# A change to a kernel

A Trainium2 kernel in raw Bass. Each change is traced through the code before it is run; then its result is given, and at the end why.

## The inputs

From the reference program:

~~~python
D_MODEL = 1024
BATCH = 1
SEQ = 1024
DEPTH = 1
SSD_HEADS = 8
SSD_HEAD_DIM = 64
SSD_INNER = SSD_HEADS * SSD_HEAD_DIM
SSD_GROUPS = 2
SSD_STATE = 128
SSD_CONV = 4
SSD_CHUNK = 128
SSD_XBC = SSD_INNER + 2 * SSD_GROUPS * SSD_STATE
DT_MIN = 0.001
DT_MAX = 0.1
MLA_HEADS = 8
MLA_NOPE = 64
MLA_ROPE = 32
MLA_QK = MLA_NOPE + MLA_ROPE
MLA_V = 64
MLA_Q_RANK = 256
MLA_KV_RANK = 128
MLA_INNER = MLA_HEADS * MLA_V
ROPE_THETA = 10000.0
ATTN_BLOCK = 128
MAX_POS_OFFSET = 4096
D_MIX = SSD_INNER + MLA_INNER
IN_SPLITS = (SSD_INNER, SSD_XBC, SSD_HEADS, MLA_Q_RANK, MLA_KV_RANK, MLA_ROPE)
D_IN_PROJ = sum(IN_SPLITS)
MOE_GROUPS = 4
MOE_EXPERTS_PER_GROUP = 8
MOE_EXPERTS = MOE_GROUPS * MOE_EXPERTS_PER_GROUP
MOE_TOP_K = 2
MOE_FF = 256
N_MOD = 6
EPS = 1e-6
kernel_name = "hymba_ssd_mla_hmoe_block"
~~~

The reference program's inputs, by name, type and shape:

~~~text
x: float32 [1, 1024, 1024]
c: float32 [1, 1024]
positions: int32 [1, 1024]
ada_w: float32 [1, 1024, 6144]
ada_b: float32 [1, 6144]
pre_norm_mix: float32 [1, 1024]
post_norm_mix: float32 [1, 1024]
pre_norm_ffn: float32 [1, 1024]
post_norm_ffn: float32 [1, 1024]
w_in: float32 [1, 1024, 1960]
conv_w: float32 [1, 4, 1024]
conv_b: float32 [1, 1024]
dt_bias: float32 [1, 8]
a_log: float32 [1, 8]
d_skip: float32 [1, 8]
ssd_norm: float32 [1, 512]
q_norm: float32 [1, 256]
w_uq: float32 [1, 256, 8, 96]
kv_norm: float32 [1, 128]
w_ukv: float32 [1, 128, 8, 128]
mla_out_norm: float32 [1, 512]
w_out: float32 [1, 1024, 1024]
w_group_router: float32 [1, 1024, 4]
b_group_router: float32 [1, 4]
w_expert_router: float32 [1, 1024, 32]
b_expert_router: float32 [1, 4, 8]
w_gate: float32 [1, 32, 1024, 256]
w_up: float32 [1, 32, 1024, 256]
w_down: float32 [1, 32, 256, 1024]
~~~

## The kernel

This version passes the check below. Parts that the changes do not touch are left out, as marked.

~~~python
import math
from contextlib import ExitStack
import numpy as np
import concourse.bass as bass
from concourse import mybir
F32 = mybir.dt.float32
BF16 = mybir.dt.bfloat16
I32 = mybir.dt.int32
ALU = mybir.AluOpType
ACT = mybir.ActivationFunctionType
AX_X = mybir.AxisListType.X
P = 128
EPS = 1e-6
ROPE_THETA = 10000.0
NEG = -1.0e30
# ... lines 16 to 18 left out
def hybrid_block(nc, x, c, positions, ada_w, ada_b, pre_norm_mix, post_norm_mix, pre_norm_ffn,
# ... lines 20 to 22 left out
    _, T, D = x.shape
    NT = T // P
    KC = D // P
# ... lines 26 to 38 left out
    HR = ROPE // 2
    QC = RQ // P
    REST = H + RQ + RKV + ROPE
    NG, EPG = b_expert_router.shape[1:]
    E = NG * EPG
# ... lines 44 to 46 left out
    HALF = 512
# ... lines 48 to 50 left out
    with ctx:
        def sem(name):
            return ctx.enter_context(nc.semaphore(name))
        at = [(nc.sbuf_base + 31) // 32 * 32]
        def keep(name, shape, dt=F32):
            n = int(np.prod(shape[1:])) * (2 if dt == BF16 else 4)
            t = nc.alloc_sbuf_tensor_at(name, shape, dt, offset=at[0])
            at[0] += (n + 31) // 32 * 32
            return t
        ident = keep("ident", [P, P])
        ones = keep("ones", [P, P])
        tri = keep("tri", [P, P])
        tri_lt = keep("tri_lt", [P, P])
        iota_row = keep("iota_row", [P, P])
# ... lines 65 to 68 left out
        A2 = keep("A2", [P, D])
        B2 = keep("B2", [P, D])
# ... lines 71 to 77 left out
        FRONT = at[0]
# ... lines 79 to 98 left out
        rstd = keep("rstd", [P, 8, NT])
        modc = keep("modc", [P, 2 * KC])
        b1_col = keep("b1_col", [P, 2, KC])
        rb_row = keep("rb_row", [P, NG + E])
# ... lines 103 to 105 left out
        HT = P // 2
        RING = 6
        NTILE = (E + 2 * T // HT) // 2
# ... lines 109 to 115 stand in the diff
        tok_id = keep("tok_id", [P, NT])
        REGION = at[0]
        def place(name, off, shape, dt=F32):
            return nc.alloc_sbuf_tensor_at(name, shape, dt, offset=REGION + off)
        W_IN_B = KC * w_in.shape[2] * 4
        R_A = 0
# ... lines 122 to 124 left out
        R_U = R_Z + NT * IN_SSD * 4
        LAT = REST - H
        R_S = R_U + NT * LAT * 4
# ... lines 128 to 174 left out
        h2_T = place("h2_T", R_A + 81920, [P, KC, P])
        cat = big("cat", R_A + 86016)
        cat_T = [place(f"cat_T{i}", o, [P, KC, P]) for i, o in enumerate((R_A + 90112, R_S))]
        h2 = [big(f"h2_{i}", R_U + 4096 * i) for i in range(2)]
        x2 = [big(f"x2_{i}", R_S + 4096 * (i + 1)) for i in range(2)]
        y_sc = big("y_sc", R_S + 12288)
        h2_rows = nc.dram_tensor("h2_rows", [T, D], F32).ap()
# ... lines 182 to 218 stand in the diff
        SLOT = (2 * KC + 4 * FC) * FF // UNIT
        ring = place("ring", R_A, [P, (R_END + 4096) // (4 * UNIT), UNIT])
        slots = [ring[:, o // (4 * UNIT):o // (4 * UNIT) + SLOT, :].rearrange("p a b -> p (a b)") for o in W_OFF]
# ... lines 222 to 235 left out
        PE_TILES = (1, 3, 5, 7)
        x2_all = place("x2_all", R_A + 88064, [P, NT, D])
        w_diag = place("w_diag", R_A + 120832, [P, 2 * len(PE_TILES), P])
        PS = ctx.enter_context(nc.psum_tensor("PS", [P, 8, HALF], F32))
        BANK = [PS[:, i, :] for i in range(8)]
# ... lines 241 to 245 left out
        NAMES = """c_loaded small_loaded masks_made x_loaded0 x_loaded1 x_loaded2 x_loaded3 x_loaded4 x_loaded5 x_loaded6 x_loaded7
# ... lines 247 to 250 left out
            w_up_loaded kpe_step kpe_spread cn_done cT_done cT_read rope_step kn_done kn_act kn_dve qn_done qn_act qn_dve
# ... lines 252 to 265 stand in the diff
            consts_read kpe_step kpe_spread cn_done cT_done cT_read rope_step kn_done kn_act kn_dve qn_done qn_act qn_dve
            kpeT_done kpe_act kpe_dve kpe_copied pad_zeroed qpe_done qpeT_done qpe_act qpe_dve v_done v_read w_up_loaded trig_done c_sq_done angle_done""".split()
        S.update({new: S[old] for new, old in zip(LATE, EARLY, strict=False)})
        assert len(LATE) <= len(EARLY)
# ... lines 270 to 338 left out
            def link(ins):
                pool_steps[0] += 1
                ins.then_inc(S["pool_step"], 1)
                pool.wait_ge(S["pool_step"], pool_steps[0])
# ... lines 343 to 447 left out
        def _(dve):
# ... lines 449 to 453 left out
            def link(ins):
                dve.wait_ge(S["dve_step"], mark(ins))
# ... lines 456 to 463 left out
            def ada_chunk(n):
# ... lines 465 to 467 left out
                if k == 0:
                    if part:
                        dve.wait_ge(S["mod_summed"], 4 * part - 3)
                    ins = dve.tensor_scalar(acc[:, :], buf[:, :], c_act[:, 0:1], None, ALU.mult)
                else:
                    ins = dve.scalar_tensor_tensor(acc[:, :], buf[:, :], c_act[:, k:k + 1], acc[:, :],
# ... lines 474 to 677 left out
        QUAD = NT // 2
# ... lines 679 to 690 left out
        with nc.Block() as block:
# ... lines 692 to 705 left out
                def link(ins):
                    pool_steps[0] += 1
                    ins.then_inc(S["pool_step"], 1)
                    pool.wait_ge(S["pool_step"], pool_steps[0])
# ... lines 710 to 791 left out
            def _(dve):
# ... lines 793 to 850 left out
                for st in range(UNITS + 5):
# ... lines 852 to 862 left out
                    for q in range(GROUPS):
# ... lines 864 to 869 left out
                        if st == last_unit(q) + 5:
                            p, t0 = q // 2, (1 - q % 2) * QUAD
# ... lines 872 to 1010 left out
        EB = NG
        ROUND = float(2 ** 23)
        STEPS = 23
        def gather(pool, n):
            pool.indirect_dma_start(x_g[n % 2][:, :], None, h2_rows,
                                    bass.IndirectOffsetOnAxis(ap=idx_i[:, n:n + 1], axis=0),
                                    bounds_check=T - 1, oob_is_err=False).then_inc(S[f"xg_loaded{n % 2}"], 16)
# ... lines 1018 to 1025 left out
        def tile(t):
            return 0 <= t < NT
        with nc.Block() as block:
            @block.sync
            def _(sp):
# ... lines 1031 to 1043 stand in the diff
                    sp.wait_ge(S["h2_done"], t + 1)
                    sp.dma_start(h2_rows[t * P:(t + 1) * P, :], h2[t % 2][:, :]).then_inc(S[f"h2_stored{t % 2}"], 16)
                    if t + 2 < NT:
                        load_x(t + 2)
                    if t == NT - 3:
                        sp.wait_ge(S["ssd_y"], NT)
                        load_expert(sp, 0, 0)
                        sp.wait_ge(S["cat_done"], NT)
                        load_expert(sp, 1, 1)
                        load_expert(sp, 2, 2)
                    if t == NT - 2:
                        sp.wait_ge(S["catT_done"], NT)
                        sp.wait_ge(S["yo_done"], NT - 1)
# ... lines 1057 to 1096 left out
            def _(pool):
# ... lines 1098 to 1111 left out
                def gated_y(ch):
# ... lines 1113 to 1115 left out
                    pool.tensor_tensor(y, y, xsk[ch % 2][:, :], ALU.add).then_inc(S["ssd_ysum"], 1)
                    pool.wait_ge(S["ssd_ysum"], ch + 1)
                    pool.tensor_tensor(zs[:, ch, :], y, zs[:, ch, :], ALU.mult).then_inc(S["ssd_y"], 1)
                for t in range(-3, NT):
# ... lines 1120 to 1124 left out
                        decayed(t + 3)
                    if tile(t + 2):
# ... lines 1127 to 1132 stand in the diff
                    pool.wait_ge(S[f"h2_stored{u}"], 16 * NT // 2)
# ... lines 1134 to 1136 left out
                def scatter(n):
# ... lines 1138 to 1140 left out
                    pool.indirect_dma_start(y_rows, bass.IndirectOffsetOnAxis(ap=dst_i[:, n:n + 1], axis=0),
                                            y_e[b][:, :], None,
                                            bounds_check=2 * T - 1, oob_is_err=False).then_inc(S[f"ye_stored{b}"], 16)
# ... lines 1144 to 1155 left out
                pool.sem_inc(S["moe_stored"], 1)
# ... lines 1157 to 1159 left out
            def _(pe):
# ... lines 1161 to 1205 left out
                def diagonal(ch):
                    pe.wait_ge(S["ssd_xd"], ch + 1)
                    if ch:
                        pe.wait_ge(S["ssd_offr"], ch)
# ... lines 1210 to 1214 left out
                                         xd[ch % 2][:, h * HD:(h + 1) * HD], start=True, stop=True)
# ... lines 1216 to 1221 stand in the diff
                    if t >= 3:
                        pe.wait_ge(S["lg_read"], t - 2)
                    for k in range(KC):
                        last = pe.transpose(BANK[4 + k // 4][:, k % 4 * P:(k % 4 + 1) * P], cat[:, k::KC], ident[:, :])
                    last.then_inc(S["catT_done"], 1)
                def project(t, m0, m1):
                    for m in range(m0, m1):
                        j, k = m // KC, m % KC
                        if m == 0:
                            pe.wait_ge(S["catT_act"], t + 1)
                            pe.wait_ge(S["catT_dve"], t + 1)
# ... lines 1233 to 1236 left out
                        last = pe.matmul(BANK[6 + j], cat_T[t % 2][:, k, :],
# ... lines 1238 to 1251 stand in the diff
                    pe.wait_ge(S["h2T_dve"], t + 1)
                    for k in range(KC):
                        last = pe.matmul(BANK[4][:, 0:NG + E], h2_T[:, k, :], w_r[:, k, :], start=(k == 0), stop=(k == KC - 1))
                    last.then_inc(S["lg_done"], 1)
                for t in range(-3, NT):
                    if tile(t + 2):
                        diagonal(t + 2)
# ... lines 1259 to 1298 stand in the diff
                        pe.wait_ge(S[f"xg_loaded{n % 2}"], 16 * (n // 2 + 1))
                    for k in range(KC // 2) if lower else range(KC // 2, KC):
                        last = pe.transpose(BANK[k // 4][:, k % 4 * P:(k % 4 + 1) * P], x_g[n % 2][:, k::KC], ident[:, :])
# ... lines 1302 to 1372 left out
            def _(act):
# ... lines 1374 to 1397 left out
                def cat_half(t):
# ... lines 1399 to 1403 left out
                    last.then_inc(S["catT_act"], 1)
                def out_square(t):
                    act.wait_ge(S["yo_done"], t + 1)
                    act.wait_ge(S["y_sq_done"], min(2 * (t + 2), 2 * NT))
# ... lines 1408 to 1411 left out
                def x2_square(t):
                    act.wait_ge(S["x2_done"], t + 1)
                    act.wait_ge(S["yo_sq"], t + 1)
                    act.wait_ge(S["y_sq_done"], min(2 * (t + 3), 2 * NT))
                    act.activation(junk[:, :], x2[t % 2][:, :], ACT.Square, scale=D ** -0.5,
# ... lines 1417 to 1422 stand in the diff
                        .then_inc(S["h2T_act"], 1)
                for t in range(-3, NT):
                    if tile(t):
# ... lines 1426 to 1431 stand in the diff
                        y_squares(t + 2)
# ... lines 1433 to 1440 left out
                        cat_half(t + 2)
# ... lines 1442 to 1450 stand in the diff
                    if n >= 2:
                        act.wait_ge(S["gu_done"], n - 1)
                    act.activation(xg_T[b][:, 0:KC // 2, :], BANK[0].rearrange("p (k n) -> p k n", n=P), ACT.Copy)\
                        .then_inc(S["tx_act"], 1)
# ... lines 1455 to 1469 left out
                def nearer(n, w, need):
# ... lines 1471 to 1474 left out
                    act.activation(near_gu[:, 0, :], w[:, 0 * KC * FF:1 * KC * FF], ACT.Copy).then_inc(S["near_gu_act"], 1)
                def nearer_down(n, w):
                    if n:
                        act.wait_ge(S["dn_done"], n)
                    act.activation(near_dn[0][:, :], w[:, 2 * KC * FF + 0 * D:2 * KC * FF + 1 * D], ACT.Copy).then_inc(S["near_dn_act"], 1)
                def run(lo, hi):
# ... lines 1481 to 1489 stand in the diff
                        silu(n)
                        if n + 1 < hi:
                            tx(n + 1)
# ... lines 1493 to 1514 left out
            def _(dve):
                def link(ins):
                    step_dve[0] += 1
                    ins.then_inc(S["dve_step"], 1)
                    dve.wait_ge(S["dve_step"], step_dve[0])
# ... lines 1520 to 1563 left out
                def state_of(ch):
                    dve.wait_ge(S["ssd_state"], ch + 1)
                    if ch:
                        dve.wait_ge(S["ssd_prevd"], ch)
                        dve.wait_ge(S["ssd_off"], ch)
                        ins = dve.tensor_tensor(state[:, :], BANK[0], state_d[:, :], ALU.add)
                    else:
                        ins = dve.tensor_copy(state[:, :], BANK[0])
                    ins.then_inc(S["ssd_prev"], 1)
                def y_diag(ch):
                    y = y_part[ch % 2][:, :]
                    dve.wait_ge(S["ssd_diag"], ch + 1)
                    if ch:
                        dve.wait_ge(S["ssd_offr"], ch)
                        ins = dve.tensor_tensor(y, BANK[3], y, ALU.add)
                    else:
                        ins = dve.tensor_copy(y, BANK[3])
# ... lines 1581 to 1588 left out
                def cat_half(t):
                    dve.wait_ge(S["catT_done"], t + 1)
                    if t >= 2:
                        dve.wait_ge(S["yo_done"], t - 1)
                    dve.tensor_tensor(cat_T[t % 2][:, KC // 2:, :], BANK[5].rearrange("p (k n) -> p k n", n=P),
                                      cat_gain[:, KC // 2:].unsqueeze(2).to_broadcast([P, KC // 2, P]), ALU.mult)\
                        .then_inc(S["catT_dve"], 1)
                def scaled_out(t):
                    dve.wait_ge(S["rstd_yo"], t + 1)
# ... lines 1598 to 1600 left out
                def x2_of(t):
                    dve.wait_ge(S["y_out"], t + 1)
                    dve.wait_ge(S[f"x_res_loaded{t % 2}"], 16 * (t // 2 + 1))
                    dve.tensor_tensor(x2[t % 2][:, :], y_sc[:, :], x2[t % 2][:, :], ALU.add).then_inc(S["x2_done"], 1)
                def h2_of(t):
# ... lines 1606 to 1616 stand in the diff
                        dve.wait_ge(S["lg_done"], t)
                    dve.tensor_copy(h2_T[:, KC // 2:, :], BANK[5].rearrange("p (k n) -> p k n", n=P))\
# ... lines 1619 to 1625 stand in the diff
                    if tile(t + 3):
# ... lines 1627 to 1644 stand in the diff
                        masked(t + 3, 0)
# ... lines 1646 to 1650 left out
                        y_off(t + 3)
# ... lines 1652 to 1740 stand in the diff
                link(dve.tensor_reduce(off_f, off_hit, AX_X, ALU.add))
# ... lines 1742 to 1748 stand in the diff
                    if n >= 2:
                        dve.wait_ge(S["gu_done"], n - 1)
                    dve.tensor_copy(xg_T[b][:, KC // 2:, :], BANK[1].rearrange("p (k n) -> p k n", n=P)).then_inc(S["tx_dve"], 1)
# ... lines 1752 to 1779 left out
                def run(lo, hi):
# ... lines 1781 to 1789 stand in the diff
                        gated(n)
                        th(n)
                        if n + 1 < hi:
                            tx(n + 1)
# ... lines 1794 to 1801 left out
                last.then_inc(S["w_diag"], 1)
# ... lines 1803 to 1822 left out
def kernel(**inputs):
# ... lines 1824 to 1833 left out
    shape = inputs["x"].shape
# ... lines 1835 to 1838 left out
~~~

## The check

Each version is built for the chip and then run in the instruction-level simulator with its race detector on. The run must end, and the outputs must be finite and agree with the reference within bounds. A version can fail by a data race, a semaphore race, a deadlock, NaN or inf, wrong values, a read of memory that it has not written, or a refusal by the build. The simulator fills memory that was never written with NaN and refuses most reads of bytes that still belong to an earlier tile.

## Change 1, to the kernel above

~~~diff
--- before.py
+++ after.py
@@ -109,7 +109,7 @@
         assert 2 * NTILE <= P
         idx_i = keep("idx_i", [P, NTILE], I32)
         dst_i = keep("dst_i", [P, NTILE], I32)
-        slot_i = keep("slot_i", [P, 2, NT], I32)
+        v_tab = keep("v_tab", [P, 2, NT])
         wts = keep("wts", [P, 2, NT])
         free_i = keep("free_i", [P, E], I32)
         pair_i = keep("pair_i", [P, 2], I32)
@@ -182,37 +182,32 @@
         y_rows = nc.dram_tensor("y_rows", [2 * T, D], F32).ap()
         x2_rows = nc.dram_tensor("x2_rows", [T, D], F32).ap()
         w_r = place("w_r", SLIM + 14 * 256, [P, KC, NG + E])
-        logits = nc.alloc_sbuf_tensor_at("logits", [P, NT, NG + E], F32, offset=FRONT)
+        LANE = HT
+        front = lambda name, off, shape: nc.alloc_sbuf_tensor_at(name, shape, F32, offset=FRONT + off)
+        logits = front("logits", 0, [P, NT, NG + E])
+        both = front("both", 1152, [P, NT, E])
+        before = front("before", 2176, [P, NT, E])
+        lm, cand = (front(f"lm{i}", 3200 + 128 * i, [P, E]) for i in range(2))
+        g_max, m1, m2 = (front(f"top{i}", 3584 + 32 * i, [P, NT]) for i in range(3))
+        code = front("code", 3680, [P, 1])
+        g_code, g_mask = (front(f"g_code{i}", 3712 + 32 * i, [P, NG]) for i in range(2))
+        rev = front("rev", 3776, [P, E])
+        rank, high, lane = (front(f"rank{i}", 3904 + 64 * i, [P, 2, NT]) for i in range(3))
+        g_ex = front("g_ex", 4096, [P, NT, NG])
+        g_sum, e2, den = (front(f"den{i}", 4224 + 32 * i, [P, NT]) for i in range(3))
         R_RT = R_A + 161792
         R_XG = R_RT + 16384
-        rt = [place(f"rt{i}", R_RT + 1024 * i, [P, NT, E]) for i in range(7)]
-        oh1, oh2, lm, cand, both, rank, lm2 = (t[:, :, :] for t in rt)
-        before = place("before", R_RT + 7168, [P, NT + 1, E])[:, :, :]
-        row_oh = place("row_oh", R_XG, [P, 2 * NT, P], BF16)[:, :, :]
-        col_oh = place("col_oh", R_RT + 8320, [P, 2 * NT, 2, NTILE], BF16)[:, :, :, :]
-        MISC = R_RT + 14976
-        upto = place("upto", MISC, [P, E])[:, :]
-        off_row, off_hit = (place(f"off_row{i}", MISC + 128 + 128 * i, [P, E])[:, :] for i in range(2))
-        he_f, off_f, half_p = (place(f"he{i}", MISC + 512 + 32 * i, [P, 1])[:, :] for i in range(3))
-        RS_ = R_RT + 10368
+        lane_oh = place("lane_oh", R_S + 16384, [P, 2, NT, LANE])
+        picked = place("picked", R_S + 20480, [P, 2, NT, E])
+        prod = place("prod", R_S + 22528, [P, 2, NT, E])
+        half_oh = place("half_oh", R_S + 12288, [P, 2, NT, 2 * NTILE])
+        late = lambda name, i, shape: place(name, R_S + 4096 + 128 * i, shape)
+        n_half, base_t, zero32, incl, upto, off_row, off_hit = (late(f"late{i}", i, [P, E])[:, :] for i in range(7))
+        he_f, off_f = (late(f"he{i}", 7 + i, [P, 1])[:, :] for i in range(2))
+        base_j, half_j = (late(f"base_j{i}", 9 + i, [P, 2, NT]) for i in range(2))
+        put_f = place("put_f", R_S + 4096 + 128 * 11, [P, 2, NTILE])
         HID_BANK = (4, 7)
         assert FF == FC * P and FC == len(HID_BANK)
-        tiny = lambda name, i, shape, dt=F32: place(name, RS_ + 128 * i, shape, dt)
-        g_max, m1, m2, mn = (tiny(f"tiny{i}", i, [P, NT])[:, :] for i in range(4))
-        g_eq, g_cand, g_oh, g_ex = (tiny(f"tinyg{i}", 4 + i, [P, NT, NG])[:, :, :] for i in range(4))
-        g_sum, e2, den = (tiny(f"tinys{i}", 8 + i, [P, NT])[:, :] for i in range(3))
-        n_half, base_t, zero32 = (tiny(f"tinyc{i}", 11 + i, [P, E])[:, :] for i in range(3))
-        incl = place("incl", MISC + 384, [P, E])[:, :]
-        slot_f = tiny("slot_f", 18, [P, 2, NT])[:, :, :]
-        col_i = tiny("col_i", 19, [P, 2, NT], I32)[:, :, :]
-        row_i = tiny("row_i", 20, [P, 2, NT], I32)[:, :, :]
-        col_f = tiny("col_f", 21, [P, 2, NT])[:, :, :]
-        row_f = tiny("row_f", 22, [P, 2, NT])[:, :, :]
-        put_f = place("put_f", RS_ + 128 * 26, [P, 2, NTILE])
-        place_p = tiny("place_p", 30, [P, 2])[:, :]
-        place_t = tiny("place_t", 31, [P, NT])[:, :]
-        assert 2 * P <= 256
-        which = place("which", RS_ + 128 * 32, [P, NT, NTILE], BF16)[:, :, :]
         W_OFF = [R_A + 32768, R_A + 57344, R_A + 112640, R_A + 88064, R_A, R_A + 137216]
         assert len(W_OFF) == RING and all(o % 32 == 0 for o in W_OFF) and E * 4 == 128
         UNIT = 8
@@ -252,14 +247,15 @@
             kpeT_done kpe_act kpe_dve kpe_copied pad_zeroed qpe_done qpeT_done qpe_act qpe_dve v_done v_read
             qk_done max_done exp_done pT_done pT_dve pT_act pv_done inv_done o_copied oT_done o_read dt_pos dt_exp a_exp adt_done cums_done cums_read cums_exp ssd_xT ssd_cb ssd_rows
             ssd_diag ssd_off ssd_state ssd_cbm ssd_arg ssd_xd ssd_xsk ssd_m ssd_y1 ssd_prev ssd_b ssd_exp
-            ssd_xds ssd_prevd ssd_y ssd_offr rstd_y rstd_yo rstd_x2 w_out_loaded ssd_ysum y_sq_done cat_done catT_done catT_act catT_dve yo_done
+            ssd_xds ssd_prevd ssd_y ssd_offr b2_T b2_act b2_dve w_out_loaded ssd_ysum y_sq_done cat_done catT_done catT_act catT_dve yo_done
             yo_sq y_out x_res_loaded0 x_res_loaded1 x2_done x2_sq h2_half h2_done h2_stored0 h2_stored1 h2T_done
             h2T_act h2T_dve lg_done lg_read w_r_loaded router_exp rt_both ranks_done slots_done idx_done
             idx_read route_act w_loaded0 w_loaded1 w_loaded2 w_loaded3 w_loaded4 w_loaded5 pool_step dve_step""".split()
         S = {n: sem(n) for n in NAMES}
         LATE = """tx_done tx_act tx_dve gu_done silu_done hid_done th_done th_read dn_done ye_act ye_dve ye_stored0
             ye_stored1 w_ready w_here tx_half x2_stored0 x2_stored1 x2_back near_gu_act near_gu_dve near_dn_act near_dn_dve pair_step pairs_made xg_loaded0 xg_loaded1 ya_scaled ysum_done ysum_sq o_scaled o_done o_stored yg_loaded0 yg_loaded1 yg_loaded2
-            yg_loaded3 yg_loaded4 yg_loaded5 yg_loaded6 yg_loaded7 moe_stored w_diag ysum_pe""".split()
+            yg_loaded3 yg_loaded4 yg_loaded5 yg_loaded6 yg_loaded7 moe_stored w_diag ysum_pe
+            rstd_y rstd_yo rstd_x2 c_done c_read a2_T wr_ready rank_early rev_made""".split()
         EARLY = """x_loaded0 x_loaded1 win_x_loaded0 win_rest_loaded ada_loaded0 ada_loaded1 ada_loaded2 ada_row_loaded
             c_ready ada_step acc_ready mod1_ready mod_rows_ready mod_summed sq_done xn_done xT_done hT_act
             hT_dve unit_done unit_act unit_dve z_done z_read rest_done rest_read conv_done conv_silu consts_T
@@ -1031,13 +1027,14 @@
                 def load_x(t):
                     if t >= 2:
                         sp.wait_ge(S["h2_half"], t - 1)
+                        sp.wait_ge(S["h2T_done"], t - 1)
                         sp.wait_ge(S[f"x2_stored{t % 2}"], 16 * (t // 2))
                     sp.dma_start(x2[t % 2][:, :], x[0, t * P:(t + 1) * P, :]).then_inc(S[f"x_res_loaded{t % 2}"], 16)
+                sp.dma_start(w_r[:, :, 0:NG], w_group_router[0].rearrange("(p k) n -> p k n", k=KC)).then_inc(S["w_r_loaded"], 16)
+                sp.dma_start(w_r[:, :, NG:], w_expert_router[0].rearrange("(p k) n -> p k n", k=KC)).then_inc(S["w_r_loaded"], 16)
                 sp.dma_start(w_out_sb[:, :, :], w_out[0].rearrange("(p k) n -> p k n", k=KC)).then_inc(S["w_out_loaded"], 16)
                 load_x(0)
                 load_x(1)
-                sp.dma_start(w_r[:, :, 0:NG], w_group_router[0].rearrange("(p k) n -> p k n", k=KC)).then_inc(S["w_r_loaded"], 16)
-                sp.dma_start(w_r[:, :, NG:], w_expert_router[0].rearrange("(p k) n -> p k n", k=KC)).then_inc(S["w_r_loaded"], 16)
                 for t in range(NT):
                     sp.wait_ge(S["x2_done"], t + 1)
                     sp.dma_start(x2_rows[t * P:(t + 1) * P, :], x2[t % 2][:, :]).then_inc(S[f"x2_stored{t % 2}"], 16)
@@ -1127,6 +1124,9 @@
                         inverse_root(pool, 3, t + 2, S["y_sq_done"], 2 * (t + 3), 2, "rstd_y")
                     if tile(t):
                         inverse_root(pool, 6, t, S["x2_sq"], t + 1, 1, "rstd_x2")
+                    if t == NT - 1:
+                        pool.wait_ge(S["h2_half"], NT)
+                        pool.tensor_tensor(h2[t % 2][:, :], h2[t % 2][:, :], B2[:, :], ALU.add).then_inc(S["h2_done"], 1)
                     if 0 < t + 3 < NT - 1:
                         carried(t + 3)
                 for u in range(2):
@@ -1216,6 +1216,8 @@
                     last.then_inc(S["ssd_diag"], 1)
                 def cat_T_of(t):
                     pe.wait_ge(S["cat_done"], t + 1)
+                    if t == 0:
+                        pe.wait_ge(S["wr_ready"], 1)
                     if t:
                         pe.wait_ge(S["catT_act"], t)
                         pe.wait_ge(S["catT_dve"], t)
@@ -1238,14 +1240,25 @@
                                          w_out_sb[:, k, j * HALF:(j + 1) * HALF], start=(k == 0), stop=(k == KC - 1))
                         if m == 2 * KC - 1:
                             last.then_inc(S["yo_done"], 1)
+                def row_T(v, done):
+                    for k in range(KC):
+                        last = pe.transpose(BANK[4 + k // 4][:, k % 4 * P:(k % 4 + 1) * P], v[:, k::KC], ident[:, :])
+                    last.then_inc(S[done], 1)
+                def router_row():
+                    pe.wait_ge(S["b2_act"], 1)
+                    pe.wait_ge(S["b2_dve"], 1)
+                    pe.wait_ge(S["w_r_loaded"], 32)
+                    for k in range(KC):
+                        last = pe.matmul(BANK[4][:, 0:NG + E], h2_T[:, k, :], w_r[:, k, :], start=(k == 0), stop=(k == KC - 1))
+                    last.then_inc(S["c_done"], 1)
                 def h2_T_of(t):
-                    pe.wait_ge(S["h2_done"], t + 1)
+                    pe.wait_ge(S["x2_done"], t + 1)
                     pe.wait_ge(S["catT_act"], min(t + 3, NT))
                     pe.wait_ge(S["catT_dve"], min(t + 3, NT))
                     if t:
                         pe.wait_ge(S["lg_read"], t)
                     for k in range(KC):
-                        last = pe.transpose(BANK[4 + k // 4][:, k % 4 * P:(k % 4 + 1) * P], h2[t % 2][:, k::KC], ident[:, :])
+                        last = pe.transpose(BANK[4 + k // 4][:, k % 4 * P:(k % 4 + 1) * P], x2[t % 2][:, k::KC], ident[:, :])
                     last.then_inc(S["h2T_done"], 1)
                 def route(t):
                     pe.wait_ge(S["h2T_act"], t + 1)
@@ -1259,40 +1272,57 @@
                     if tile(t + 3):
                         turned(t + 3)
                         decay_rows(t + 3, 0)
+                    if t == -3:
+                        row_T(B2, "b2_T")
                     if t == -1:
                         cat_T_of(0)
                         pe.wait_ge(S["w_out_loaded"], 16)
-                    if tile(t - 1):
-                        if t == 1:
-                            pe.wait_ge(S["w_r_loaded"], 32)
+                    if 1 <= t < NT - 1:
                         route(t - 1)
                     if tile(t + 1):
                         project(t + 1, 0, 4)
+                    if t == NT - 2:
+                        h2_T_of(t)
                     if tile(t + 3):
                         decay_rows(t + 3, 1)
+                    if t == -2:
+                        router_row()
                     if tile(t + 1):
                         project(t + 1, 4, 8)
                     if tile(t + 2) and t >= -1:
                         cat_T_of(t + 2)
+                    if t == NT - 2:
+                        route(t)
                     if tile(t + 1):
                         project(t + 1, 8, 12)
                     if tile(t + 3):
                         states(t + 3)
+                    if t == -2:
+                        pe.wait_ge(S["c_read"], 1)
+                        row_T(A2, "a2_T")
                     if tile(t + 1):
                         project(t + 1, 12, 14)
-                    if tile(t):
+                    if 0 <= t < NT - 2:
                         h2_T_of(t)
                     if tile(t + 1):
                         project(t + 1, 14, 16)
+                pe.wait_ge(S["rt_both"], NT - 1)
+                pe.matmul(BANK[1][:, 0:(NT - 1) * E], tri_lt[:, :], both[:, 0:NT - 1, :].rearrange("p t e -> p (t e)"), start=True, stop=False)
+                pe.matmul(BANK[1][:, 0:(NT - 1) * E], ones[:, :], before[:, 0:NT - 1, :].rearrange("p t e -> p (t e)"), start=False, stop=True)\
+                    .then_inc(S["rank_early"], 1)
+                h2_T_of(NT - 1)
                 route(NT - 1)
-                pe.wait_ge(S["rt_both"], 1)
-                bf = both.rearrange("p t e -> p (t e)")
-                pe.matmul(BANK[1][:, 0:NT * E], tri_lt[:, :], bf, start=True, stop=False)
-                pe.matmul(BANK[1][:, 0:NT * E], ones[:, :], before[:, 0:NT, :].rearrange("p t e -> p (t e)"), start=False, stop=True)
-                pe.matmul(BANK[2][:, 0:E], ones[:, :], before[:, NT, :], start=True, stop=True).then_inc(S["ranks_done"], 1)
-                pe.wait_ge(S["slots_done"], 1)
-                for j in range(2 * NT):
-                    last = pe.matmul(BANK[3][:, 0:2 * NTILE], row_oh[:, j, :], col_oh[:, j, :, :].rearrange("p a n -> p (a n)"), start=(j == 0), stop=(j == 2 * NT - 1))
+                pe.wait_ge(S["rt_both"], NT)
+                pe.matmul(BANK[2][:, 0:E], ones[:, :], before[:, NT - 1, :], start=True, stop=False)
+                pe.matmul(BANK[2][:, 0:E], ones[:, :], both[:, NT - 1, :], start=False, stop=True)
+                pe.matmul(BANK[3][:, 0:E], tri_lt[:, :], both[:, NT - 1, :], start=True, stop=False)
+                pe.matmul(BANK[3][:, 0:E], ones[:, :], before[:, NT - 1, :], start=False, stop=True).then_inc(S["ranks_done"], 1)
+                for j in range(2):
+                    pe.wait_ge(S["slots_done"], j + 1)
+                    for t in range(NT):
+                        for u in range(2):
+                            last = pe.matmul(BANK[6][u * LANE:(u + 1) * LANE, 0:NTILE], lane_oh[:, j, t, :], half_oh[:, j, t, u::2],
+                                             start=(j == 0 and t == 0), stop=(j == 1 and t == NT - 1))
                 last.then_inc(S["idx_done"], 1)
                 def tokens_T(n, lower):
                     if lower:
@@ -1417,6 +1447,7 @@
                                    accum_out=stat[:, 6, t:t + 1]).then_inc(S["x2_sq"], 1)
                 def h2T_half(t):
                     act.wait_ge(S["h2T_done"], t + 1)
+                    act.wait_ge(S["c_done"], 1)
                     if t:
                         act.wait_ge(S["lg_done"], t)
                     act.activation(h2_T[:, 0:KC // 2, :], BANK[4].rearrange("p (k n) -> p k n", n=P), ACT.Copy)\
@@ -1426,6 +1457,10 @@
                         out_square(t)
                     if tile(t + 3):
                         b_of(t + 3)
+                    if t == -3:
+                        act.wait_ge(S["b2_T"], 1)
+                        act.activation(h2_T[:, 0:KC // 2, :], BANK[4].rearrange("p (k n) -> p k n", n=P), ACT.Copy)\
+                            .then_inc(S["b2_act"], 1)
                     if t == -1:
                         cat_half(0)
                     if tile(t + 2) and t >= -1:
@@ -1442,9 +1477,9 @@
                     if tile(t):
                         h2T_half(t)
                 act.wait_ge(S["route_act"], 1)
-                act.activation(g_ex, g_ex, ACT.Exp).then_inc(S["router_exp"], 1)
+                act.activation(g_ex[:, :, :], g_ex[:, :, :], ACT.Exp).then_inc(S["router_exp"], 1)
                 act.wait_ge(S["route_act"], 2)
-                act.activation(e2, e2, ACT.Exp).then_inc(S["router_exp"], 1)
+                act.activation(e2[:, :], e2[:, :], ACT.Exp).then_inc(S["router_exp"], 1)
                 def tx(n):
                     b = n % 2
                     act.wait_ge(S["tx_half"], n + 1)
@@ -1481,9 +1516,9 @@
                     if lo == 0:
                         act.wait_ge(S["pairs_made"], 1)
                     src = source(lo)
-                    tx(lo)
                     nearer(lo, *src)
                     nearer_down(lo, src[0])
+                    tx(lo)
                     for n in range(lo, hi):
                         if n + 1 < hi:
                             src = source(n + 1)
@@ -1606,11 +1641,11 @@
                     dve.wait_ge(S["rstd_x2"], t + 1)
                     if t >= 2:
                         dve.wait_ge(S[f"h2_stored{t % 2}"], 16 * (t // 2))
-                        dve.wait_ge(S["h2T_done"], t - 1)
                     dve.scalar_tensor_tensor(h2[t % 2][:, :], x2[t % 2][:, :], rstd[:, 6, t:t + 1], A2[:, :], ALU.mult, ALU.mult)\
                         .then_inc(S["h2_half"], 1)
-                    dve.wait_ge(S["h2_half"], t + 1)
-                    dve.tensor_tensor(h2[t % 2][:, :], h2[t % 2][:, :], B2[:, :], ALU.add).then_inc(S["h2_done"], 1)
+                    if t < NT - 1:
+                        dve.wait_ge(S["h2_half"], t + 1)
+                        dve.tensor_tensor(h2[t % 2][:, :], h2[t % 2][:, :], B2[:, :], ALU.add).then_inc(S["h2_done"], 1)
                 def h2T_half(t):
                     dve.wait_ge(S["h2T_done"], t + 1)
                     if t:
@@ -1619,7 +1654,54 @@
                         .then_inc(S["h2T_dve"], 1)
                 def logits_of(t):
                     dve.wait_ge(S["lg_done"], t + 1)
-                    dve.tensor_tensor(logits[:, t, :], BANK[4][:, 0:NG + E], rb_row[:, :], ALU.add).then_inc(S["lg_read"], 1)
+                    dve.wait_ge(S["rstd_x2"], t + 1)
+                    dve.scalar_tensor_tensor(logits[:, t, :], BANK[4][:, 0:NG + E], rstd[:, 6, t:t + 1], rb_row[:, :], ALU.mult, ALU.add)\
+                        .then_inc(S["lg_read"], 1)
+                def choose(t):
+                    dve.wait_ge(S["lg_read"], t + 1)
+                    lg = logits[:, t, 0:NG]
+                    link(dve.tensor_reduce(g_max[:, t:t + 1], lg, AX_X, ALU.max))
+                    link(dve.scalar_tensor_tensor(g_code[:, :], lg, g_max[:, t:t + 1], rev[:, 0:NG], ALU.is_equal, ALU.mult))
+                    link(dve.tensor_reduce(code[:, :], g_code[:, :], AX_X, ALU.max))
+                    link(dve.tensor_scalar(g_mask[:, :], g_code[:, :], code[:, :], NEG, ALU.is_lt, ALU.mult))
+                    link(dve.tensor_tensor(lm[:, :].rearrange("p (g e) -> p g e", e=EPG), logits[:, t, EB:].rearrange("p (g e) -> p g e", e=EPG),
+                                           g_mask[:, :].unsqueeze(2).to_broadcast([P, NG, EPG]), ALU.add))
+                    for j, top in enumerate((m1, m2)):
+                        link(dve.tensor_reduce(top[:, t:t + 1], lm[:, :], AX_X, ALU.max))
+                        link(dve.scalar_tensor_tensor(cand[:, :], lm[:, :], top[:, t:t + 1], rev[:, :], ALU.is_equal, ALU.mult))
+                        link(dve.tensor_reduce(code[:, :], cand[:, :], AX_X, ALU.max))
+                        link(dve.tensor_scalar(picked[:, j, t, :], cand[:, :], code[:, :], None, ALU.is_equal))
+                        if j == 0:
+                            link(dve.scalar_tensor_tensor(lm[:, :], picked[:, 0, t, :], -3.0e38, lm[:, :], ALU.mult, ALU.add))
+                    ins = dve.tensor_tensor(both[:, t, :], picked[:, 0, t, :], picked[:, 1, t, :], ALU.add)
+                    if t < NT - 1:
+                        link(ins)
+                        ins = dve.tensor_tensor(before[:, t + 1, :], before[:, t, :], both[:, t, :], ALU.add)
+                    ins.then_inc(S["rt_both"], 1)
+                def own_rank(t0, t1, b):
+                    n = t1 - t0
+                    rk = BANK[b][:, 0:n * E].rearrange("p (t e) -> p t e", e=E)
+                    for j in range(2):
+                        ins = dve.tensor_tensor(prod[:, j, t0:t1, :], picked[:, j, t0:t1, :], rk, ALU.mult)
+                    link(ins)
+                    link(dve.tensor_reduce(rank[:, :, t0:t1], prod[:, :, t0:t1, :], AX_X, ALU.add))
+                    r, hi, lo = (v[:, :, t0:t1] for v in (rank, high, lane))
+                    link(dve.tensor_scalar(hi, r, 1.0 / HT, 0.4921875, ALU.mult, ALU.subtract))
+                    link(dve.tensor_scalar(hi, hi, ROUND, None, ALU.add))
+                    link(dve.tensor_scalar(lo, hi, ROUND, -float(HT), ALU.subtract, ALU.mult))
+                    link(dve.tensor_tensor(lo, lo, r, ALU.add))
+                def lanes(t0, t1):
+                    n = t1 - t0
+                    for j in range(2):
+                        ins = dve.tensor_tensor(lane_oh[:, j, t0:t1, :], iota_row[:, 0:LANE].unsqueeze(1).to_broadcast([P, n, LANE]),
+                                                lane[:, j, t0:t1].unsqueeze(2).to_broadcast([P, n, LANE]), ALU.is_equal)
+                    link(ins)
+                def lane_values(t0, t1):
+                    n = t1 - t0
+                    for j in range(2):
+                        ins = dve.tensor_tensor(lane_oh[:, j, t0:t1, :], lane_oh[:, j, t0:t1, :],
+                                                v_tab[:, j, t0:t1].unsqueeze(2).to_broadcast([P, n, LANE]), ALU.mult)
+                    link(ins)
                 for t in range(-3, NT):
                     if tile(t + 2):
                         y_diag(t + 2)
@@ -1627,18 +1709,26 @@
                         xd_of(t + 3)
                     if t == -1:
                         cat_half(0)
+                    if t == NT - 1:
+                        dve.wait_ge(S["rank_early"], 1)
+                        own_rank(0, NT - 1, 1)
                     if tile(t):
                         scaled_out(t)
                         x2_of(t)
-                    if tile(t - 1):
+                    if t == NT - 1:
+                        lanes(0, NT - 1)
+                    if 1 <= t < NT - 1:
                         logits_of(t - 1)
                     if tile(t + 3):
                         arg_of(t + 3, 0)
                         cb_of(t + 3)
                         xsk_of(t + 3)
+                    if t == -3:
+                        dve.wait_ge(S["b2_T"], 1)
+                        dve.tensor_copy(h2_T[:, KC // 2:, :], BANK[5].rearrange("p (k n) -> p k n", n=P)).then_inc(S["b2_dve"], 1)
                     if tile(t + 2) and t >= -1:
                         joined(t + 2)
-                    if tile(t):
+                    if 0 <= t < NT - 1:
                         h2_of(t)
                     if tile(t + 3):
                         arg_of(t + 3, 1)
@@ -1652,89 +1742,64 @@
                     if 0 <= t + 3 < NT - 1:
                         state_of(t + 3)
                     if t == -2:
+                        dve.wait_ge(S["c_done"], 1)
+                        dve.tensor_tensor(rb_row[:, :], BANK[4][:, 0:NG + E], rb_row[:, :], ALU.add).then_inc(S["c_read"], 1)
+                        dve.wait_ge(S["a2_T"], 1)
+                        dve.tensor_tensor(w_r[:, :, :], w_r[:, :, :],
+                                          PS[:, 4:6, :].rearrange("p a (k n) -> p (a k) n", n=P)[:, :, 0:1].to_broadcast([P, KC, NG + E]),
+                                          ALU.mult).then_inc(S["wr_ready"], 1)
                         joined(0)
+                    if t == -1:
+                        dve.memset(before[:, 0, :], 0.0)
+                        for j in range(2):
+                            dve.tensor_scalar(v_tab[:, j, :], tok_id[:, :], 2.0, float(1 + j), ALU.mult, ALU.add)
+                        dve.tensor_scalar(rev[:, :], iota_row[:, 0:E], -1.0, 64.0, ALU.mult, ALU.add).then_inc(S["rev_made"], 1)
+                    if 1 <= t < NT - 1:
+                        if t == 1:
+                            dve.wait_ge(S["rev_made"], 1)
+                        choose(t - 1)
                     if tile(t):
                         h2T_half(t)
+                    if t == NT - 2:
+                        logits_of(t)
+                        choose(t)
+                h2_of(NT - 1)
                 logits_of(NT - 1)
-                dve.wait_ge(S["lg_read"], NT)
-                for u in range(2):
-                    dve.wait_ge(S[f"x2_stored{u}"], 16 * NT // 2)
-                Lg, Le = logits[:, :, 0:NG], logits[:, :, EB:]
-                wide = lambda v, n: v.unsqueeze(2).to_broadcast([P, NT, n])
-                iota = lambda n: iota_row[:, 0:n].unsqueeze(1).to_broadcast([P, NT, n])
-                def first_of_max(v, top, tmp, onehot, n):
-                    link(dve.tensor_reduce(top, v, AX_X, ALU.max))
-                    link(dve.tensor_tensor(tmp, v, wide(top, n), ALU.is_equal))
-                    link(dve.scalar_tensor_tensor(tmp, tmp, -64.0, iota(n), ALU.mult, ALU.add))
-                    link(dve.tensor_reduce(mn, tmp, AX_X, ALU.min))
-                    link(dve.tensor_tensor(onehot, tmp, wide(mn, n), ALU.is_equal))
-                first_of_max(Lg, g_max, g_cand, g_oh, NG)
-                dve.tensor_tensor(g_ex, Lg, wide(g_max, NG), ALU.subtract).then_inc(S["route_act"], 1)
-                link(dve.tensor_scalar(g_eq, g_oh, 1.0, -NEG, ALU.subtract, ALU.mult))
-                grouped = lambda v: v.rearrange("p t (g e) -> p t g e", e=EPG)
-                link(dve.tensor_tensor(grouped(lm), grouped(Le), g_eq.unsqueeze(3).to_broadcast([P, NT, NG, EPG]), ALU.add))
-                first_of_max(lm, m1, cand, oh1, E)
-                link(dve.scalar_tensor_tensor(lm2, oh1, -3.0e38, lm, ALU.mult, ALU.add))
-                first_of_max(lm2, m2, cand, oh2, E)
-                dve.tensor_tensor(e2, m2, m1, ALU.subtract).then_inc(S["route_act"], 1)
-                link(dve.tensor_tensor(both, oh1, oh2, ALU.add))
-                dve.memset(before[:, 0, :], 0.0)
+                choose(NT - 1)
+                wide = lambda v, n: v[:, :].unsqueeze(2).to_broadcast([P, NT, n])
+                dve.tensor_tensor(g_ex[:, :, :], logits[:, :, 0:NG], wide(g_max, NG), ALU.subtract).then_inc(S["route_act"], 1)
+                dve.tensor_tensor(e2[:, :], m2[:, :], m1[:, :], ALU.subtract).then_inc(S["route_act"], 1)
+                lane_values(0, NT - 1)
+                dve.wait_ge(S["x2_stored0"], 16 * NT // 2)
                 dve.memset(zero32, 0.0)
-                link(dve.tensor_copy(before[:, 1, :], both[:, 0, :]))
-                for t in range(1, NT):
-                    ins = dve.tensor_tensor(before[:, t + 1, :], before[:, t, :], both[:, t, :], ALU.add)
-                    if t < NT - 1:
-                        link(ins)
-                ins.then_inc(S["rt_both"], 1)
-                dve.wait_ge(S["router_exp"], 1)
-                link(dve.tensor_reduce(g_sum, g_ex, AX_X, ALU.add))
-                dve.wait_ge(S["router_exp"], 2)
-                link(dve.scalar_tensor_tensor(den, e2, 1.0, g_sum, ALU.add, ALU.mult))
-                link(dve.reciprocal(wts[:, 0, :], den))
-                dve.tensor_tensor(wts[:, 1, :], wts[:, 0, :], e2, ALU.mult)
-                for j in range(2):
-                    dve.tensor_scalar(place_p[:, j:j + 1], tok_id[:, 0:1], 2.0, float(1 + j), ALU.mult, ALU.add)
-                link(dve.tensor_scalar(place_t, iota_row[:, 0:NT], 2.0 * P, None, ALU.mult))
                 dve.wait_ge(S["ranks_done"], 1)
                 link(dve.tensor_scalar(n_half, BANK[2][:, 0:E], 1.0, 1.0 / HT, ALU.max, ALU.mult))
                 link(dve.tensor_scalar(n_half, n_half, 0.49, ROUND, ALU.add, ALU.add))
-                link(dve.tensor_scalar(n_half, n_half, -ROUND, float(HT), ALU.add, ALU.mult))
+                link(dve.tensor_scalar(n_half, n_half, -ROUND, None, ALU.add))
                 link(dve.tensor_tensor_scan(incl, n_half, zero32, 0.0, ALU.add, ALU.add))
                 link(dve.tensor_tensor(base_t, incl, n_half, ALU.subtract))
-                ex = lambda v: v.unsqueeze(1).to_broadcast([P, NT, E])
-                rk = BANK[1][:, 0:NT * E].rearrange("p (t e) -> p t e", e=E)
-                link(dve.tensor_tensor(rank, rk, ex(base_t), ALU.add))
-                for j, oh in enumerate((oh1, oh2)):
-                    link(dve.tensor_tensor(cand, oh, rank, ALU.mult))
-                    link(dve.tensor_reduce(slot_f[:, j, :], cand, AX_X, ALU.add))
-                link(dve.tensor_copy(slot_i[:, :, :], slot_f))
-                link(dve.tensor_scalar(col_i, slot_i[:, :, :], 7, None, ALU.logical_shift_right))
-                link(dve.tensor_scalar(row_i, slot_i[:, :, :], P - 1, None, ALU.bitwise_and))
-                link(dve.tensor_copy(col_f, col_i))
-                link(dve.tensor_copy(row_f, row_i))
-                rf, cf = (v.rearrange("p j t -> p (j t)") for v in (row_f, col_f))
-                link(dve.tensor_tensor(row_oh, iota_row[:, :].unsqueeze(1).to_broadcast([P, 2 * NT, P]),
-                                       rf.unsqueeze(2).to_broadcast([P, 2 * NT, P]), ALU.is_equal))
+                own_rank(NT - 1, NT, 3)
+                lanes(NT - 1, NT)
+                lane_values(NT - 1, NT)
+                flat2 = lambda v: v[:, :, :].rearrange("p j t -> p (j t)")
+                link(dve.tensor_tensor(prod[:, :, :, :].rearrange("p j t e -> p (j t) e"), picked[:, :, :, :].rearrange("p j t e -> p (j t) e"),
+                                       base_t.unsqueeze(1).to_broadcast([P, 2 * NT, E]), ALU.mult))
+                link(dve.tensor_reduce(flat2(base_j), prod[:, :, :, :].rearrange("p j t e -> p (j t) e"), AX_X, ALU.add))
+                link(dve.scalar_tensor_tensor(flat2(half_j), flat2(high), -ROUND, flat2(base_j), ALU.add, ALU.add))
                 for j in range(2):
-                    tiles = slice(j * NT, (j + 1) * NT)
-                    link(dve.tensor_tensor(which, iota_row[:, 0:NTILE].unsqueeze(1).to_broadcast([P, NT, NTILE]),
-                                           cf[:, tiles].unsqueeze(2).to_broadcast([P, NT, NTILE]), ALU.is_equal))
-                    dve.tensor_scalar(col_oh[:, tiles, 0, :], which, place_p[:, j:j + 1], None, ALU.mult)
-                    ins = dve.tensor_tensor(col_oh[:, tiles, 1, :], which, place_t.unsqueeze(2).to_broadcast([P, NT, NTILE]), ALU.mult)
-                    if j == 0:
-                        link(ins)
-                ins.then_inc(S["slots_done"], 1)
+                    dve.tensor_tensor(half_oh[:, j, :, :], iota_row[:, 0:2 * NTILE].unsqueeze(1).to_broadcast([P, NT, 2 * NTILE]),
+                                      half_j[:, j, :].unsqueeze(2).to_broadcast([P, NT, 2 * NTILE]), ALU.is_equal)\
+                        .then_inc(S["slots_done"], 1)
                 dve.wait_ge(S["idx_done"], 1)
-                link(dve.tensor_scalar(put_f[:, 0, :], BANK[3][:, 0:NTILE], 0.0, float(2 * T + 1), ALU.is_equal, ALU.mult))
-                link(dve.scalar_tensor_tensor(put_f[:, 0, :], BANK[3][:, 0:NTILE], -1.0, put_f[:, 0, :], ALU.add, ALU.add))
-                link(dve.tensor_tensor(put_f[:, 1, :], put_f[:, 0, :], BANK[3][:, NTILE:2 * NTILE], ALU.add))
+                link(dve.tensor_scalar(put_f[:, 0, :], BANK[6][:, 0:NTILE], 0.0, float(2 * T + 1), ALU.is_equal, ALU.mult))
+                link(dve.scalar_tensor_tensor(put_f[:, 1, :], BANK[6][:, 0:NTILE], -1.0, put_f[:, 0, :], ALU.add, ALU.add))
                 link(dve.tensor_copy(dst_i[:, :], put_f[:, 1, :]))
                 dve.tensor_scalar(idx_i[:, :], dst_i[:, :], 1, None, ALU.logical_shift_right).then_inc(S["idx_read"], 1)
-                dve.tensor_scalar(free_i[:, :], incl, float(HT), None, ALU.add).then_inc(S["pair_step"], 1)
+                dve.tensor_scalar(free_i[:, :], incl, 1.0, None, ALU.add).then_inc(S["pair_step"], 1)
                 for i, o in enumerate(W_OFF):
-                    dve.memset(off_row[:, i::RING], float(o // (4 * UNIT)))
-                link(dve.tensor_scalar(half_p, tok_id[:, 0:1], float(HT), None, ALU.mult))
-                link(dve.tensor_scalar(upto, incl, half_p, None, ALU.is_le))
+                    ins = dve.memset(off_row[:, i::RING], float(o // (4 * UNIT)))
+                link(ins)
+                link(dve.tensor_scalar(upto, incl, tok_id[:, 0:1], None, ALU.is_le))
                 link(dve.tensor_reduce(he_f, upto, AX_X, ALU.add))
                 link(dve.tensor_scalar(he_f, he_f, float(E - 1), None, ALU.min))
                 link(dve.scalar_tensor_tensor(off_hit, iota_row[:, 0:E], he_f, off_row, ALU.is_equal, ALU.mult))
@@ -1742,7 +1807,14 @@
                 dve.tensor_copy(pair_i[:, 0:1], off_f)
                 dve.tensor_scalar(pair_i[:, 1:2], he_f, 1.0, None, ALU.add)
                 dve.wait_ge(S["pair_step"], 1)
-                dve.tensor_scalar(free_i[:, :], free_i[:, :], 7, None, ALU.logical_shift_right).then_inc(S["pairs_made"], 1)
+                dve.wait_ge(S["x2_stored1"], 16 * NT // 2)
+                dve.wait_ge(S["h2_done"], NT)
+                dve.tensor_scalar(free_i[:, :], free_i[:, :], 1, None, ALU.logical_shift_right).then_inc(S["pairs_made"], 1)
+                dve.wait_ge(S["router_exp"], 2)
+                link(dve.tensor_reduce(g_sum[:, :], g_ex[:, :, :], AX_X, ALU.add))
+                link(dve.scalar_tensor_tensor(den[:, :], e2[:, :], 1.0, g_sum[:, :], ALU.add, ALU.mult))
+                link(dve.reciprocal(wts[:, 0, :], den[:, :]))
+                dve.tensor_tensor(wts[:, 1, :], wts[:, 0, :], e2[:, :], ALU.mult)
                 def tx(n):
                     b = n % 2
                     dve.wait_ge(S["tx_done"], n + 1)
@@ -1781,9 +1853,9 @@
                     if lo == 0:
                         dve.wait_ge(S["pairs_made"], 1)
                     src = slot_of(dve, 2 * lo + 1)
-                    tx(lo)
                     nearer(lo, src)
                     nearer_down(lo, src)
+                    tx(lo)
                     for n in range(lo, hi):
                         if n + 1 < hi:
                             src = slot_of(dve, 2 * n + 3)
~~~

### Trace

1. Hunks in order. With T=1024: NT=8, KC=8, E=32, NG=4, HT=64, NTILE=32.
 - `slot_i` becomes `v_tab`.
 - Router buffers move to FRONT+0..4320, R_S+4096..5760 and R_S+12288..24576.
 - Semaphores: `b2_*` are new; `rstd_*`, `c_done`, `c_read`, `a2_T`, `wr_ready`, `rank_early`, `rev_made` become LATE aliases.
 - SP: `w_r` loads move first; `load_x` gains an `h2T_done` wait.
 - Pool: adds B2 for the last h2.
 - PE: `row_T`, `router_row`, transposes of x2 instead of h2, split rank matmuls in banks 1, 2, 3, index matmuls in bank 6.
 - ACT: B2 copy, a `c_done` wait, `tx` after `nearer`.
 - DVE: `choose`, `own_rank`, `lanes`, `lane_values`, folding of A2/B2 into the router, a new slot computation.

2. Layout. `logits` is 8·36·4=1152 bytes, `both` and `before` 1024 each, ending at 3200. `lm`/`cand` end at 3456, the tops at 3680, `rev` at 3904, the rank trio at 4096, `g_ex` at 4224, the den trio at 4320. None of these overlap. At R_S, `half_oh` 12288..16384 covers `y_sc`; `lane_oh`, `picked` and `prod` run to 24576; the late scratch lies in `x2[0]` (R_S+4096). What else lives at FRONT+1152 or R_S+16384 is left out, so no finding rests on it.

3. Does scratch overwrite live `x2[0]`? `dve.wait_ge(S["x2_stored0"], 16 * NT // 2)` precedes `dve.memset(zero32, 0.0)`. The transpose of x2 for t=6 is covered by DVE's own `h2T_done` wait in `h2T_half(6)`, and the squares by `rstd_x2`. `half_oh` is written after `x2_of(7)`, the last reader of `y_sc`, whose completion feeds PE through `x2_done` before `ranks_done`. Closed.

4. Semaphores. LATE counts 44+9=53; EARLY counts 8+10+11+13+15=57, so the assert holds. `rstd_y` maps to `kpe_dve`, `rev_made` to `v_read`. The clearing code is left out; old LATE already reached `kpe_act` in the same family. NAMES loses three and gains three.

5. Router folding. At t=-3 PE transposes B2 into banks 4 and 5, ACT copies bank 4 and DVE bank 5 into `h2_T`. At t=-2 `router_row` waits `b2_act`, `b2_dve` and `w_r_loaded` 32. DVE waits `c_done`, adds into `rb_row`, increments `c_read`; PE then transposes A2; DVE scales `w_r` and increments `wr_ready`, on which `cat_T_of(0)` waits. Could this cycle? `states(1)` on PE precedes the `c_read` wait, so DVE's `state_of(1)` is fed before DVE waits `c_done`; `joined(0)` is needed only at PE t=-1. No cycle. The columns `v[:, k::KC]` match `(p k)`, and banks 4:6 merge to 8 steps of 128. `x2·rstd·A2·W + B2·W + b` is the same logit. `h2_T` overwriting is guarded by `c_done` on ACT and by DVE's earlier wait on the same value.

6. The x2 pipeline. `load_x(2)` waits `h2_half` 1, `h2T_done` 1 and `x2_stored0` 16. A middle trip, t=3: PE routes 2, then `h2_T_of(3)` waits `lg_read` 3, given by `logits_of(2)` in DVE trip 3. At t=6 PE issues route(5), `h2_T_of(6)`, route(6); DVE runs `logits_of(5)`, `h2_of(6)`, `choose(5)`, `h2T_half(6)`, `logits_of(6)`, `choose(6)`, none needing later project work of trip 6. At t=7 DVE waits `rank_early`; PE needs `rt_both` 7, and choose(0..6) gave it. Then `x2_of(7)` releases `h2_T_of(7)`. No deadlock. Pool's last `h2_done` follows `h2_half` 8, itself after DVE's seventh.

7. `choose`. `rev` is 64−index, so the maximum code is the first maximum. `before[:, 0]`, `v_tab` and `rev` precede `rev_made`, which DVE waits at t=1. `before` has NT entries, and index t+1 is written only for t<7. Closed.

8. Rank matmuls. Bank 1 takes 224 columns; banks 2 and 3 hold the last row-tile's sums. In bank 6 the halves u=0 and u=1 occupy partitions 0..63 and 64..127, separate quadrants; the Trainium skill's PSUM page states that groups in different quadrants of one bank are independent. `start` is set once per half. Closed.

9. `own_rank` arithmetic, by hand. The lines are `hi, r, 1.0 / HT, 0.4921875, ALU.mult, ALU.subtract`, then `hi, hi, ROUND, None, ALU.add`, with `ROUND = float(2 ** 23)`. The intention is floor(r/64).
 - r=64: 1−0.4921875=0.5078; plus 8388608 rounds to 8388609, floor 1. Correct.
 - r=63: 0.4921875; rounds to 8388608, floor 0. Correct.
 - r=0: −0.4921875; the sum lies below 2^23, where fp32 steps are 0.5, not 1. The neighbours are 8388607.5 and 8388608; the nearer is 8388607.5. So `hi − ROUND` = −0.5.
 - r=15: −0.2578 is nearer −0.5 than 0. r=16: −0.2422 goes to 0.
 Does wider arithmetic inside the engine rescue it? The skill's VectorE page gives fp32 compute, and `hi` is stored as fp32 anyway, so 8388607.5 survives exactly. Ranks 0 to 15 of every expert are wrong. The `n_half` rounding adds 0.49 to a positive value, so it stays above 2^23 and is right.

10. Following it. For r=0, lane = (−0.5)·(−64)+0 = 32. `half_j` = −0.5 + `base_j`, a half-integer, and `half_oh` compares it with integer `iota_row`, so no column matches and the pair's row of `half_oh` is zero. Bank 6 is 0 in those slots. `put_f` becomes 2T+1−1=2T; `bounds_check=2 * T - 1` drops that scatter. The pair's `y_rows` row is never written. Every expert with any token loses its first up to 16 pairs, on every schedule.

11. Consequence. `y_rows` is an internal DRAM tensor with only the scatters as printed writers; the `yg_loaded` loads bring it back for the weighted sum (those lines are left out). Unwritten rows hold NaN in the simulator, and NaN times a weight stays NaN. Were the rows finite, expert output would be missing instead, giving wrong values.

12. Remaining: `wts` is computed after `pairs_made`; its consumers come much later. At the start of `run`, ACT and DVE both put `nearer` before `tx`.

13. Ranking. No race or cycle appears in the printed lines. The rounding of negative fractions at 2^23 is certain and independent of schedule. Forecast: dropped pairs leave rows of `y_rows` unwritten, and NaN reaches the output; finite wrong values come second.

Verdict before the run: it produces NaN or inf (chance of passing: 6 in 100).

### Result

The version produced NaN or inf.

~~~text
NonfiniteError: y_rows has 242688 nan elements, 92.578125%
~~~

## Trying a fix

Steps 9 to 11 found it. 242688 elements are 237 rows of `D` = 1024; at 92.578125% the read covers 256 rows, likely one row-tile's two picks, where ranks are mostly below 16. The repair must keep `hi` where fp32 steps by 1; raising `ROUND` mends every use together.

~~~diff
--- before.py
+++ after.py
@@ -1006,5 +1006,5 @@
             load_down(eng, e, r)
         EB = NG
-        ROUND = float(2 ** 23)
+        ROUND = float(3 * 2 ** 22)
         STEPS = 23
         def gather(pool, n):
~~~

At 12582912 fp32 steps by 1 on both sides, so rank 0 gives 12582912 and floor 0, rank 63 gives 0 and rank 64 gives 1; no rank falls on a tie. `n_half` still rounds up correctly. All printed subtractions use the same constant. The remaining risk is a later fault that the NaN stop hid, chiefly the order between the late `wts` writes and their readers, which are left out. Chance of passing: 85 in 100.

The patched version passed the check.

The run confirms the cause and the patch cures it: the floor is right from rank 0, no order is added and nothing of the change is given up. The one constant also serves `n_half`, which was already right and still rounds up. The forecast's doubt about the late `wts` writes rested on left-out lines; the passing check reports no fault there. The patched version was not run on a chip.

## Why change 1 failed

The rule is fp32 spacing: adding 2^23 rounds a fraction to the nearest integer only while the sum stays between 2^23 and 2^24, where the step is 1, since just below 2^23 the step is 0.5. The Trainium skill's VectorE page gives FP32 compute.

The kernel before change 1 used an integer shift and mask on `slot_i`; its `n_half` rounding adds only positive values.

A chip would lose the same pairs and read whatever those DRAM rows held (not run).

The trace in hindsight. The trace's forecast of unwritten rows and NaN was right. Step 9 decided it, with steps 10 and 11 carrying -0.5 through to unwritten rows; its values for ranks 0, 15, 16, 63 and 64 recompute. Step 8 is false in "banks 2 and 3 hold the last row-tile's sums": bank 2 adds `before[:, NT - 1, :]` and `both[:, NT - 1, :]` through `ones`, giving each expert's total over all eight tiles; only bank 3 holds the last tile's ranks. Step 4 leaves semaphore clearing to left-out lines, step 11 the `yg_loaded` reads, and step 12 the consumers of `wts`. The failing run settles step 11's NaN against finite values; the patched version changes none of the layout, semaphores or ordering of steps 2 to 8.

To carry over. When a floor is made by adding a large constant in fp32, work the smallest input by hand: if the biased value can be negative, 2^23 leaves half steps below it, while 1.5·2^23 keeps unit steps on both sides for values within 2^22 of zero.
